# A change to a kernel

A Trainium2 kernel in raw Bass. Each change is traced through the code before it is run; then its result is given, and at the end why.

## The inputs

From the reference program:

~~~python
D_MODEL = 1024
BATCH = 1
SEQ = 1024
DEPTH = 2
DEC_BATCH = 8
DEC_SEQ = 1
PAST_LEN = 256
PAGE_SIZE = 128
N_MIXERS = 2
N_A_LAYERS = (DEPTH + 1) // 2
N_B_LAYERS = DEPTH // 2
WINDOWS = (128, 512, 2048)
DILATIONS = (1, 4, 16)
N_GROUPS = 3
A_HEADS = 8
A_HEAD_DIM = 64
A_BLOCK = 128
R_HEADS = 4
R_QK_DIM = D_MODEL // R_HEADS
R_V_DIM = 2 * R_QK_DIM
R_CHUNK = 128
FFN_HIDDEN = ((8 * D_MODEL + 3 * 256 - 1) // (3 * 256)) * 256
ROPE_THETA = 10000.0
EPS = 1e-6
kernel_name = "dilated_window_retention_hybrid_step"
_drawn_inputs = setup_inputs
def setup_inputs(seed: int = 0) -> dict:
    key = jax.random.key(seed)
    ks = jax.random.split(key, 24)
    f32 = jnp.float32
    def nrm(k, shape, scale):
        return scale * jax.random.normal(k, shape, f32)
    a_width = A_HEADS * A_HEAD_DIM
    r_in = R_HEADS * (2 * R_QK_DIM + 2 * R_V_DIM)
    return {
        "x_prompt": nrm(ks[0], (BATCH, SEQ, D_MODEL), 1.0),
        "x_sample": nrm(ks[1], (DEC_BATCH, DEC_SEQ, D_MODEL), 1.0),
        "cache_kv_g0": nrm(ks[2], (N_A_LAYERS, DEC_BATCH, min(WINDOWS[0], PAST_LEN), 2, A_HEADS, A_HEAD_DIM), 1.0),
        "cache_kv_g1": nrm(ks[3], (N_A_LAYERS, DEC_BATCH, min(WINDOWS[1], PAST_LEN), 2, A_HEADS, A_HEAD_DIM), 1.0),
        "cache_kv_g2": nrm(ks[4], (N_A_LAYERS, DEC_BATCH, min(WINDOWS[2], PAST_LEN), 2, A_HEADS, A_HEAD_DIM), 1.0),
        "state_retention": nrm(ks[5], (N_B_LAYERS, DEC_BATCH, R_HEADS, R_QK_DIM, R_V_DIM), 1.0),
        "mix_norm": 1.0 + nrm(ks[6], (DEPTH, D_MODEL), 0.1),
        "ffn_norm": 1.0 + nrm(ks[7], (DEPTH, D_MODEL), 0.1),
        "a_w_qkv": nrm(ks[8], (N_A_LAYERS, D_MODEL, N_GROUPS * 3 * a_width), D_MODEL ** -0.5),
        "a_q_norm": 1.0 + nrm(ks[9], (N_A_LAYERS, N_GROUPS, A_HEAD_DIM), 0.1),
        "a_k_norm": 1.0 + nrm(ks[10], (N_A_LAYERS, N_GROUPS, A_HEAD_DIM), 0.1),
        "a_w_o": nrm(ks[11], (N_A_LAYERS, a_width, D_MODEL), a_width ** -0.5),
        "r_w_in": nrm(ks[12], (N_B_LAYERS, D_MODEL, r_in), D_MODEL ** -0.5),
        "r_out_norm": 1.0 + nrm(ks[13], (N_B_LAYERS, R_HEADS, R_V_DIM), 0.1),
        "r_w_o": nrm(ks[14], (N_B_LAYERS, R_HEADS * R_V_DIM, D_MODEL), (R_HEADS * R_V_DIM) ** -0.5),
        "f_w_gate": nrm(ks[15], (DEPTH, D_MODEL, FFN_HIDDEN), D_MODEL ** -0.5),
        "f_w_up": nrm(ks[16], (DEPTH, D_MODEL, FFN_HIDDEN), D_MODEL ** -0.5),
        "f_w_down": nrm(ks[17], (DEPTH, FFN_HIDDEN, D_MODEL), FFN_HIDDEN ** -0.5),
    }
def setup_inputs(seed=0):
    import zlib
    import numpy as np
    out = dict(_drawn_inputs(seed))
    spreads = {}
    factors = {'a_q_norm': 2.956}
    for name, (base, spread) in spreads.items():
        noise = np.random.default_rng([zlib.crc32(name.encode()), seed]).standard_normal(out[name].shape)
        drawn = base * np.exp(spread * noise) if base else spread * noise
        out[name] = __import__('jax').numpy.asarray(drawn.astype(out[name].dtype))
    for name, factor in factors.items():
        out[name] = (out[name] * factor).astype(out[name].dtype)
    return out
~~~

## The kernel

This version passes the check below. Parts that the changes do not touch are left out, as marked.

~~~python
from contextlib import ExitStack
import concourse.bass as bass
from concourse import mybir
F32 = mybir.dt.float32
F32R = mybir.dt.float32r
ALU = mybir.AluOpType
ACT = mybir.ActivationFunctionType
AX = mybir.AxisListType
P = 128
D = 1024
KC = D // P
NS, NP = 8, 1024
T = NS + NP
# ... lines 14 to 18 left out
G, H, DH = 3, 8, 64
AW = H * DH
RH, RQ, RV = 4, 256, 512
# ... lines 22 to 27 left out
RS = 4
# ... lines 29 to 34 left out
J_FFN1 = J_RO + RH * RO_J
U_QKV = 0
U_WO = U_QKV + 6 * G
U_FFN0 = U_WO + 3
U_R1 = U_FFN0 + 3 * FG
U_RO = U_R1 + 6 * RH
U_FFN1 = U_RO + 3 * RH
UNITS = U_FFN1 + 3 * FG
AU = G * NP // P
M_ORDER = (1, 2, 0, 3, 4, 5, 6, 7, 8)
PAIRS = 3 * G
TILES = PAIRS * MT
QB, RW = 3, 3
AT_PIECES = [2 if a // 8 == 2 else 1 for a in range(AU)]
AT_PREV = [1 <= a < 8 or 8 <= a < 16 and a % 2 == 1 for a in range(AU)]
QS = 4
HEAD_ORDER = (2, 4, 3, 5, 0, 6, 1, 7)
TURN_ORDER = (1, 2, 0, 3)
# ... lines 53 to 63 stand in the diff
    return (ch + RS - 1) % RS
def tile_done(n):
    return 2 * MT * (n // MT) + 6 * (n % MT // 3) + n % 3 + 4
def tile_stores(n):
    return 4 if M_ORDER[n % MT] == 0 else 1
def stores_to(n, b):
    return sum(tile_stores(x) for x in range(b, n, QB))
def r_stores_to(n, b):
    return sum(4 if x == 6 + M_ORDER.index(0) else 1 for x in range(b, n, RW))
def r_stored(h, n):
    b = n % RW
    return h * (16 * r_stores_to(27, b)) + 16 * (r_stores_to(n, b) + 1)
def tile_columns(m):
    return 0 if m == 0 else NS + P * (m - 1)
def trunk(nc, x, w, c, kv_cache, state_in, y, kv_p, kv_s, ret_p, ret_s, scratch):
    qkv_dram, acc_dram, q_dram, k_dram, v_dram, g_dram = scratch
    ctx = ExitStack()
    def sb(name, shape, dt=F32, scope=None):
        return (scope or ctx).enter_context(nc.sbuf_tensor(name, shape, dt))
# ... lines 83 to 93 left out
    ident = sb("ident", [P, P])
# ... lines 95 to 133 left out
    sb("top_hidden", [P, 4 * T], scope=top)
    gt = sb("gt", [P, 3, TS], scope=top)
    ur = sb("ur", [P, 3, TS], scope=top)
    A = ExitStack()
    hH = sb("hH", [P, KC, T], F32R, A)
    hL = sb("hL", [P, KC, T], F32R, A)
    B = ExitStack()
    xs0 = sb("xs0", [P, KC, NS], scope=B)
    B.close()
    sq = sb("sq", [P, 4, TS], scope=A)
    acc = sb("acc", [P, T], scope=A)
    rt = sb("rt", [P, TG, TS], scope=A)
    A.close()
    A = ExitStack()
    bS = sb("bS", [P, 2, NS, H], scope=A)
    bl = sb("bl", [NS * H, 4], scope=A)
    B = ExitStack()
# ... lines 151 to 163 stand in the diff
    B2 = ExitStack()
    cb = sb("cb", [P, CS, G, H, DH + 2], scope=B2)
    cw = sb("cw", [P, 2, G, H], scope=B2)
    cm = sb("cm", [P, 4, H], scope=B2)
    cp = sb("cp", [P, AW], scope=B2)
    bV = sb("bV", [P, NS, 2, AW], scope=B2)
    B2.close()
    B.close()
    B = ExitStack()
    bP = sb("bP", [NS * H, 2 * P], scope=B)
    bM = sb("bM", [P, NS, NS * H], scope=B)
    bT = sb("bT", [P, 2, NS, NS * H], scope=B)
    bD = sb("bD", [P, AW // 2], scope=B)
    bE = sb("bE", [P, 2, NS], scope=B)
    bA = sb("bA", [P, AW // 2], scope=B)
    B.close()
    A.close()
# ... lines 181 to 212 left out
    ps = ctx.enter_context(nc.psum_tensor("ps", [P, 8, 512], F32))
# ... lines 214 to 238 left out
    s_done, s_masked, m_ready, p_ready = sem("s_done"), sem("s_masked"), sem("m_ready"), sem("p_ready")
    p_turned, pt_ready, pt_ready2, pv_done, acc_ready = (sem(n) for n in ("p_turned", "pt_ready", "pt_ready2", "pv_done", "acc_ready"))
# ... lines 241 to 278 left out
    def tok(t):
        return slice(t * TS, (t + 1) * TS)
# ... lines 281 to 284 left out
    with nc.Block() as block:
        @block.gpsimd
        def _(pool):
# ... lines 288 to 295 left out
            def square_sums(n):
                for x in range(TG):
                    for k in range(1, KC):
# ... lines 299 to 301 left out
                        if k == 1:
                            pool.tensor_tensor(out, sq[:, (a - 1) % 4, :], sq[:, a % 4, :], ALU.add).then_inc(sq_used, 2)
                        else:
                            pool.wait_ge(sq_used, a)
                            pool.tensor_tensor(out, out, sq[:, a % 4, :], ALU.add).then_inc(sq_used, 1)
# ... lines 307 to 342 left out
            with pool.Fori(0, RH) as h:
                load(h, 0, first)
                load(h, 1, first)
                for ch in range(8):
                    pool.wait_ge(rsq_ready, h * 8 + (ch + 1))
                    pool.tensor_tensor(rsq[:, 0:2, :], rsq[:, 0:2, :], rsq[:, 2:4, :], ALU.add).then_inc(rsq_half, 1)
                    pool.wait_ge(rsq_half, h * 8 + (ch + 1))
                    pool.tensor_tensor(rsq[:, 0, :], rsq[:, 0, :], rsq[:, 1, :], ALU.add).then_inc(rsq_added, 1)
# ... lines 351 to 356 left out
        def _(sp):
# ... lines 358 to 361 left out
            for dst, src in ((small[:, :], c["small"]), (ident[:, :], c["ident"]),
                             (ropeC[:, :, :], c["ropeC"]), (ropeS[:, :, :], c["ropeS"]), (qkg[:, :, :], c["qkg"])):
                sp.dma_start(dst, src).then_inc(const_loaded, 16)
            sp.dma_start(xT[:, :, tok(2)], x[:, :, tok(2)]).then_inc(x_loaded[2], 16)
            for r, m in enumerate(M_ORDER):
                if r >= 3:
                    sp.wait_ge(row_sum, r - 2)
                for part in ([slice(32 * j, 32 * j + 32) for j in range(4)] if m == 0 else [slice(0, P)]):
                    rows = slice(0, 32) if m == 0 else slice(tile_columns(m), tile_columns(m) + P)
                    sp.dma_start(xr[part, r % 3, :], c["x_rows"][rows, :]).then_inc(xr_loaded[r % 3], 16)
            def pieces(src, a):
                g, i = a // 8, a % 8
                if g == 0:
                    return [(slice(0, P), src[i * P:(i + 1) * P, :])]
                if g == 1:
                    return [(slice(0, P), src.rearrange("(l r) n -> r l n", r=4)[i // 2, i % 2 * P:(i % 2 + 1) * P, :])]
                by_residue = src.rearrange("(l r) n -> r l n", r=16)
                return [(slice(q * 64, (q + 1) * 64), by_residue[2 * i + q, :, :]) for q in range(2)]
            def at_load(a, tensors, loaded):
                for s in tensors:
                    for part, src in pieces(qkv_dram[a // 8, s, NS:T, :], a):
                        sp.dma_start(qkv[part, unit_slot(a), s, :], src).then_inc(loaded[a % QS], 16)
            qk_tiles = 0
            for n in range(TILES):
                pp, m, b = n // MT, M_ORDER[n % MT], n % QB
                if n == TILES - MT:
# ... lines 388 to 392 left out
                    sp.dma_start(maskP[:, :], c["maskP"]).then_inc(table_loaded, 16)
# ... lines 394 to 406 left out
            sp.dma_start(maskD[:, :], c["maskD"]).then_inc(table_loaded, 16)
            def cache_rows(b, s):
                cols = slice(s * AW, (s + 1) * AW)
                return ((slice(0, P), 0, kv_cache[0][b, :, cols]),
                        (slice(0, 64), 1, kv_cache[1][b, :, cols].rearrange("(l r) n -> l r n", r=4)[:, 0, :]),
                        (slice(64, 80), 1, kv_cache[2][b, :, cols].rearrange("(l r) n -> l r n", r=16)[:, 0, :]),
                        (slice(80, 83), 1, qkv_dram[:, 1 + s, b, :]))
            def sample_load(b):
                if b >= 2:
                    sp.wait_ge(b_scored, b - 1)
                for part, tl, src in cache_rows(b, 0):
                    sp.dma_start(bK[part, b % 2, tl, :], src).then_inc(b_loaded[b % 2], 16)
                for part, tl, g in ((slice(0, P), 0, 0), (slice(0, 64), 1, 1), (slice(64, 80), 1, 2)):
# ... lines 420 to 429 left out
            for a in range(AU):
                sp.wait_ge(acc_ready, a + 1)
                for part, dst in pieces(acc_dram[a // 8], a):
                    sp.dma_start(dst, al[part, a % 2, :, :].rearrange("p h n -> p (h n)")).then_inc(acc_stored[a % 2], 16)
                if 1 <= a and a + QS - 1 < AU:
                    at_load(a + QS - 1, (2,), av_loaded)
                if a + QS < AU:
# ... lines 437 to 446 left out
            def cb_load(m):
                rows = slice(C_ORDER[m] * P, (C_ORDER[m] + 1) * P)
                sp.dma_start(cb[:, m % CS, :, :, :].rearrange("p g h n -> p g (h n)"),
                             acc_dram[:, rows, :].rearrange("g p n -> p g n")).then_inc(cb_loaded[m % CS], 16)
            def bv_load(b):
                for part, tl, src in cache_rows(b, 1):
                    sp.dma_start(bV[part, b, tl, :], src).then_inc(bv_loaded[b // 2], 16)
# ... lines 454 to 503 left out
            def chunk_load(h, ch):
                k, c_ = ch % RS, chunk_slot(ch)
                head = bass.ds(h, 1)
                cols = slice(NS + ch * P, NS + (ch + 1) * P)
# ... lines 508 to 585 left out
        def _(act):
            def cut_hi(u, jobs, i=0, per_u=0, per_j=0):
# ... lines 588 to 591 left out
                act.activation(wH[:, s, :], raw[:, s, :], ACT.Copy).then_inc(hi_ready[s], 1)
            def norm(n, x):
                t = T_ORDER[x] if n else x
                for k in range(KC):
                    if n or k == 0:
                        x_final(act, n, x, k)
                    act.activation(hH[:, k, tok(t)], xT[:, k, tok(t)], ACT.Copy, scale=gains[:, n, k:k + 1]).then_inc(h_hi, 1)
# ... lines 599 to 610 left out
            act.activation(tokn[:, 0, 0:1], ones[:, 0:1], ACT.Copy)
            act.wait_ge(x_loaded[0], 32)
            for k in range(KC):
# ... lines 614 to 619 left out
                if k < 4:
                    hi = act.activation(wH[:, 0, k * AW:(k + 1) * AW], raw[:, 0, k * AW:(k + 1) * AW], ACT.Copy)
                if k == 3:
                    hi.then_inc(hi_ready[0], 1)
                act.activation(hH[:, k, tok(0)], xT[:, k, tok(0)], ACT.Copy, scale=gains[:, 0, k:k + 1]).then_inc(h_hi, 1)
# ... lines 625 to 631 left out
            for n in range(TILES):
# ... lines 633 to 655 left out
                        act.activation(rq[:, k, 0:heads], ss[:, k, 0:heads], ACT.Sqrt, bias=tokn[:, 0, m:m + 1], scale=1.0 / DH).then_inc(root_q, 1)
                    qk_tiles += 1
                else:
                    if n == 2 * MT:
                        act.wait_ge(tok_ready, 1)
                    act.wait_ge(stored[n % QB], 16 * (stores_to(n, n % QB) + 1))
                    act.activation(ot[:, n % QB, 0:heads * DH], ps[:, b, 0:heads * DH], ACT.Copy, scale=tokn[:, 2, m:m + 1]).then_inc(drained[b], 1)
                if n == MT - 1:
                    act.activation(tokn[:, 3, :], tokn[:, 0, :], ACT.Sqrt, scale=1.0 / EPS).then_inc(tok_root, 1)
            for b in range(QB):
                act.wait_ge(stored[b], 16 * (stores_to(TILES, b) + 1))
            for b in range(NB):
                act.sem_inc(drained[b], G * QKV_J // NB - len(range(b, TILES, NB)))
            def queries(f):
                act.wait_ge(q_turned, f + 1)
                if f:
                    act.wait_ge(s_done, 2 * f)
# ... lines 673 to 679 stand in the diff
                q = TURN_ORDER[n]
                act.wait_ge(p_turned, 4 * a + n + 1)
                src = ps[:, 7, :].rearrange("p (x h t) -> p x h t", x=2, h=2)
# ... lines 683 to 689 stand in the diff
                exps(a, EXP_ORDER[4 * half:4 * half + 4])
            queries(0)
            queries(1)
            exps_half(0, 0)
            exps_half(0, 1)
            for a in range(AU):
                turned_odd(a, 1)
                turned_odd(a, 3)
                if a + 2 < AU:
                    queries(a + 2)
                if a + 1 < AU:
                    exps_half(a + 1, 0)
                    exps_half(a + 1, 1)
            act.wait_ge(b_step, 2)
            act.activation(bP[:, 0:211], bP[:, 0:211], ACT.Exp, bias=bl[:, 0:1], accum_out=bl[:, 1:2]).then_inc(b_exp, 1)
            cut_hi(U_WO + 2, J_WO)
            def tile_exp(m):
# ... lines 707 to 709 left out
            for m in range(NP // P):
                act.wait_ge(c_step, 4 * m + 4)
                for hh in range(H):
                    part = cb[:, m % CS, 2, hh, 0:DH]
                    mult = act.activation(part, part, ACT.Copy, scale=cw[:, m % 2, 2, hh:hh + 1])
# ... lines 715 to 717 left out
                if m:
                    act.wait_ge(co_turned, m)
                    cols = slice(NS + C_ORDER[m - 1] * P, NS + (C_ORDER[m - 1] + 1) * P)
                    act.activation(oH[:, :, cols], ps[:, 6, :].rearrange("p (c t) -> p c t", c=4), ACT.Copy).then_inc(o_hi, 1)
            act.wait_ge(co_turned, NP // P)
            cols = slice(NS + C_ORDER[-1] * P, NS + (C_ORDER[-1] + 1) * P)
            act.activation(oH[:, :, cols], ps[:, 6, :].rearrange("p (c t) -> p c t", c=4), ACT.Copy).then_inc(o_hi, 1)
            act.wait_ge(b_out, 1)
            act.activation(oH[:, :, 0:NS], ps[:, 7, 0:4 * NS].rearrange("p (c t) -> p c t", c=4), ACT.Copy).then_inc(o_hi, 1)
# ... lines 727 to 753 left out
            def r1_head(h, first):
# ... lines 755 to 767 left out
                for v, m in enumerate(M_ORDER):
# ... lines 769 to 772 left out
                    width = P if m == 0 else RV
                    act.wait_ge(job_done, h * R1_J + (J_R1 + 12 + tile_done(v)))
                    act.wait_ge(rstored[n % RW], r_stored(h, n))
                    act.activation(rw[:, n % RW, 0:width], ps[:, v % NB, 0:width], ACT.Copy, scale=tokn[:, 2, m:m + 1])\
                        .then_inc(v_ready, 1)
                    n += 1
                for u in range(2):
                    unit_cut(4 + u)
                    for q in range(6):
# ... lines 782 to 787 left out
                        act.activation(rw[:, n % RW, 0:TS], rw[:, n % RW, 0:TS], ACT.Copy,
# ... lines 789 to 792 left out
            def ro_head(h, last):
                act.wait_ge(head_loaded, h * 48 + 48)
                def y_cut(ch):
                    act.wait_ge(y_ready, h * 8 + (ch + 1))
                    act.activation(yH[:, :, NS + ch * P:NS + (ch + 1) * P], ry[:, ch % 2, :, :], ACT.Copy).then_inc(y_hi, 1)
                def z_scale(b):
                    act.wait_ge(z_loaded[b % RS], h * (32 * NS // RS) + 32 * (b // RS + 1))
                    act.activation(zS[:, b % RS, :, :], zS[:, b % RS, :, :], ACT.Copy, scale=g1).then_inc(z_scaled, 1)
# ... lines 801 to 803 left out
                for ch in range(8):
                    k = ch % 2
                    act.wait_ge(k_up, h * 8 + (ch + 1))
                    act.activation(kd[:, k, :, :], ps[:, 0, 0:2 * P].rearrange("p (f d) -> p f d", f=2), ACT.Copy,
# ... lines 808 to 818 left out
                    act.activation(state[:, :, :], ps[:, 2:4, :], ACT.Copy, scale=grow[ch]).then_inc(st_ready, 2)
# ... lines 820 to 832 left out
                act.activation(zo[:, :], ps[:, 7, 0:P], ACT.Copy, scale=zl[:, 2:3]).then_inc(zo_ready, 1)
                act.wait_ge(zy_step, h + 1)
                act.activation(yH[:, :, 0:NS], zy[:, :, :], ACT.Copy).then_inc(zy_hi, 1)
# ... lines 836 to 851 left out
        def _(pe):
# ... lines 853 to 857 left out
            def token_sums():
                for m in range(MT):
                    c0 = tile_columns(m)
                    for p0, p1 in [(0, P)] if m else [(32 * j, 32 * j + 32) for j in range(4)]:
                        mm = pe.matmul(ps[p0:p1, 6, 2 * m:2 * m + 2], acc[:, c0:c0 + p1 - p0], ones[:, 0:2], start=True, stop=True)
                mm.then_inc(ms_done, 1)
# ... lines 864 to 866 left out
            def passes(out, lhs, rhs, base=None):
                n = len(lhs)
                for k in range(n):
                    if base is not None:
                        pe.wait_ge(h_lo, base + k + 1)
                    for q, (a, b) in enumerate(((0, 0), (0, 1), (1, 0))):
                        mm = pe.matmul(out, lhs[k][a], rhs[k][b], start=(k == 0 and q == 0), stop=(k == n - 1 and q == 2))
                return mm
# ... lines 875 to 877 left out
            def tile_part(s, part, m, b, xs, base=None):
                c0 = tile_columns(m)
                if m == 0:
                    for kc in range(part * 4, part * 4 + 4):
                        for j in range(4):
                            mm = pe.matmul(ps[32 * j:32 * j + NS, b, 0:P], xs[:, kc, :], raw[:, s, kc % 4 * AW + j * P:kc % 4 * AW + (j + 1) * P],
                                           start=(kc == 0), stop=(kc == KC - 1))
                    return mm
                for kc in range(part * 4, part * 4 + 4):
# ... lines 887 to 890 left out
                    for q, (x_, w_) in enumerate(((hH, wH), (hH, wL), (hL, wH))):
                        mm = pe.matmul(ps[:, b, :], x_[:, kc, c0:c0 + P], w_[:, s, kc % 4 * AW:(kc % 4 + 1) * AW],
                                       start=(kc == 0 and q == 0), stop=(kc == KC - 1 and q == 2))
                return mm
# ... lines 895 to 930 left out
            def turn(f):
                k = f % QS
                pe.wait_ge(aqk_loaded[k], 32 * sum(AT_PIECES[k:f + 1:QS]))
                if f:
                    pe.wait_ge(ak_ready, f)
                for p in range(4):
                    mm = pe.transpose(ps[:, 1, p * P:(p + 1) * P], qkv[:, unit_slot(f), 1, p * P:(p + 1) * P], ident[:, :])
                mm.then_inc(k_turned, 1)
                if f:
                    pe.wait_ge(aq_ready, f)
                for p in range(4):
                    mm = pe.transpose(ps[:, 0, p * P:(p + 1) * P], qkv[:, unit_slot(f), 0, p * P:(p + 1) * P], ident[:, :])
                mm.then_inc(q_turned, 1)
            def scores(f):
                pe.wait_ge(aq_ready, f + 1)
                pe.wait_ge(ak_ready, f + 1)
                if f:
                    pe.wait_ge(s_masked, 4 * f)
                for n, x in enumerate(HEAD_ORDER):
# ... lines 950 to 958 stand in the diff
                q = TURN_ORDER[n]
                pe.wait_ge(p_ready, 8 * a + 2 * n + 2)
# ... lines 961 to 969 stand in the diff
                halves = (0, 1) if AT_PREV[a] else (1,)
                pe.wait_ge(av_loaded[k], 16 * sum(AT_PIECES[k:a + 1:QS]))
                if a + 1 < AU:
                    pe.wait_ge(s_masked, 4 * (a + 1) + 3)
                for n, q in enumerate(TURN_ORDER):
# ... lines 975 to 980 stand in the diff
                                           start=(hf == halves[0]), stop=(hf == 1))
                mm.then_inc(pv_done, 1)
            for b in range(NB):
                pe.wait_ge(drained[b], drain(J_WO - NB + b))
            turn(0)
            scores(0)
            turn(1)
            for a in range(AU):
                if a + 1 < AU:
                    scores(a + 1)
                for n in range(4):
                    turn_p(a, n)
                if a + 2 < AU:
                    turn(a + 2)
                values(a)
            pe.wait_ge(b_scored, NS)
            pe.wait_ge(acc_ready, AU)
            pe.transpose(ps[0:64, 3, 0:P], bS[:, 0, :, :].rearrange("p b h -> p (b h)"), ident[:, :])
            pe.transpose(ps[0:64, 3, P:P + 83], bS[0:83, 1, :, :].rearrange("p b h -> p (b h)"), ident[0:83, 0:83]).then_inc(b_turned, 1)
            pe.wait_ge(b_step, 4)
            pe.transpose(ps[:, 4, 0:64], bP[:, 0:P], ident[0:64, 0:64])
            pe.transpose(ps[0:83, 4, 64:128], bP[:, P:P + 83], ident[0:64, 0:64]).then_inc(b_pturned, 1)
            def combined(m):
# ... lines 1004 to 1006 left out
                for p in range(4):
                    mm = pe.transpose(ps[:, 6, p * P:(p + 1) * P], cp[:, p * P:(p + 1) * P], ident[:, :])
                mm.then_inc(co_turned, 1)
# ... lines 1010 to 1012 left out
                for rows, tl in ((slice(0, P), 0), (slice(0, 83), 1)):
                    for half in range(2):
                        mm = pe.matmul(ps[64 * half:64 * half + 64, 7, 0:AW // 2], bT[rows, tl, m, :], bV[rows, m, tl, half * (AW // 2):(half + 1) * (AW // 2)],
                                       start=(m == 0 and tl == 0), stop=(m == NS - 1 and tl == 1))
                if m == NS - 1:
                    mm.then_inc(b_pv, 1)
            def mixed(n):
# ... lines 1020 to 1025 left out
                if n == 14:
                    pe.wait_ge(b_diag, 1)
                    for p in range(4):
                        mm = pe.matmul(ps[:, 7, p * NS:(p + 1) * NS], bA[:, p % 2 * P:(p % 2 + 1) * P], bE[:, p // 2, :], start=True, stop=True)
                    mm.then_inc(b_out, 1)
# ... lines 1031 to 1099 left out
            def ro_head(h, last):
                for q in range(NB):
                    pe.wait_ge(drained[q], free(J_RO + q, h, RO_J))
                def keys(ch):
                    k = ch % RS
                    pe.wait_ge(r_loaded[k], h * (64 * 8 // RS) + 64 * (ch // RS + 1))
                    pe.wait_ge(kd_ready, h * 8 + (ch + 1))
                    c_ = chunk_slot(ch)
                    for f in range(2):
                        mm = pe.transpose(ps[:, 0, f * P:(f + 1) * P], rkT[:, c_, f, :], ident[:, :])
                    mm.then_inc(k_up, 1)
                    pe.wait_ge(sT_ready, h * 8 + (ch + 1))
                    for f in range(2):
                        mm = pe.matmul(ps[:, 1, 0:P], rkT[:, c_, f, :], rqT[:, c_, f, :], start=(f == 0), stop=(f == 1))
                    mm.then_inc(rs_done, 1)
# ... lines 1115 to 1119 left out
                def samples(b):
# ... lines 1121 to 1124 left out
                    for f in range(2):
                        for j in range(4):
                            mm = pe.matmul(ps[32 * j:32 * j + 32, 7, 0:P], zm[:, f, b, :], zS[:, b % RS, f, j * P:(j + 1) * P],
                                           start=(b == 0 and f == 0), stop=(b == NS - 1 and f == 1))
                    mm.then_inc(z_read, 1)
                keys(0)
                for ch in range(8):
# ... lines 1132 to 1143 left out
                    for f in range(2):
                        mm = pe.matmul(ps[:, 2 + f, :], kd[:, k, f, :], rv[:, chunk_slot(ch), :], start=(ch == 0), stop=True, skip_group_check=True)
                    mm.then_inc(up_done, 1)
                    pe.wait_ge(sT_ready, h * 8 + (ch + 2))
                    for e in range(4):
                        mm = pe.matmul(ps[:, 4 + k, e * P:(e + 1) * P], rv[:, chunk_slot(ch), e * P:(e + 1) * P], sT[:, k, :],
                                       start=(ch == 0), stop=True, skip_group_check=True)
                    mm.then_inc(ro_done, 1)
                    if ch < 7:
                        keys(ch + 1)
# ... lines 1154 to 1156 left out
                def before(n):
# ... lines 1158 to 1168 left out
                    if n == 5:
# ... lines 1170 to 1172 left out
                        pe.transpose(ps[:, 6, 0:P], zo[:, :], ident[:, :]).then_inc(zo_turned, 1)
# ... lines 1174 to 1183 left out
        def _(dve):
            tt, ts, stt = dve.tensor_tensor, dve.tensor_scalar, dve.scalar_tensor_tensor
            def cut_lo(u, i=0, per_u=0):
                s = u % SLOTS
                dve.wait_ge(hi_ready[s], hi_ready_at(u, i, per_u))
                tt(wL[:, s, :], raw[:, s, :], wH[:, s, :], ALU.subtract).then_inc(lo_ready[s], 1)
# ... lines 1190 to 1211 left out
            def samples_scaled(part):
                k4 = slice(part * 4, part * 4 + 4)
                tt(xs0[:, k4, :], xT[:, k4, 0:NS], gains[:, 0, k4].rearrange("p (k a) -> p k a", a=1).broadcast_to([P, 4, NS]), ALU.mult)
            def block_low(u, k):
                cols = slice(k * AW, (k + 1) * AW)
                return tt(wL[:, u, cols], raw[:, u, cols], wH[:, u, cols], ALU.subtract)
# ... lines 1218 to 1243 left out
            for n in range(TILES):
# ... lines 1245 to 1249 left out
                if n < MT:
                    dve.wait_ge(row_sum, n + 1)
                    for row, times in ((0, 1.0), (1, 64.0)):
                        ts(tokn[:, row, m:m + 1], tokn[:, 3, m:m + 1], times * EPS / D, times * EPS * EPS, ALU.mult, ALU.add)\
# ... lines 1254 to 1257 left out
                if pp % 3 == 2:
                    continue
# ... lines 1260 to 1263 left out
                for h in range(heads):
                    stt(out=qn[:, h, :], in0=ps[:, b, h * DH:(h + 1) * DH], scalar=ri[:, k, h:h + 1],
                        in1=qkg[:, pp // 3 * 2 + pp % 3, :], op0=ALU.mult, op1=ALU.mult)\
                        .then_inc(drained[b] if h == heads - 1 else rope_step, 1)
                steps += heads
                dve.wait_ge(rope_step, steps)
                dve.wait_ge(drained[b], n // NB + 2)
                tt(qc[:, 0:heads, :], qn[:, 0:heads, :], ropeC[:, m:m + 1, :].broadcast_to([P, heads, DH]), ALU.mult).then_inc(rope_step, 1)
                for a in range(2):
                    tt(qs[:, 0:heads, a * 32:(a + 1) * 32], qn[:, 0:heads, (1 - a) * 32:(2 - a) * 32],
                       ropeS[:, m:m + 1, a * 32:(a + 1) * 32].broadcast_to([P, heads, 32]), ALU.mult).then_inc(rope_step, 1)
                steps += 3
                dve.wait_ge(rope_step, steps)
                dve.wait_ge(stored[n % QB], 16 * (stores_to(n, n % QB) + 1))
                tt(ot[:, n % QB, 0:heads * DH].rearrange("p (h d) -> p h d", h=heads), qc[:, 0:heads, :], qs[:, 0:heads, :], ALU.add)\
                    .then_inc(rope_done, 1)
                qk_tiles += 1
            def keys(f):
# ... lines 1282 to 1303 stand in the diff
                dve.wait_ge(p_turned, 4 * a + n + 1)
                src = ps[:, 6, :].rearrange("p (x h t) -> p x h t", x=2, h=2)
# ... lines 1306 to 1312 stand in the diff
                    dve.tensor_reduce(bS[0:n, tl, b, :], bK[0:n, b % 2, tl, :].rearrange("p (h d) -> p h d", h=H), AX.X, ALU.add)\
                        .then_inc(done, 1)
            dve.wait_ge(table_loaded, 16)
            keys(0)
            for half in range(2):
                masked(0, half)
                maxima(0, half)
            keys(1)
            for a in range(AU):
                if a + 1 < AU:
                    masked(a + 1, 0)
# ... lines 1324 to 1335 stand in the diff
                    sample_scores(a - 1)
            def low_o(m):
                dve.wait_ge(o_hi, m + 1)
                cols = slice(NS + C_ORDER[m] * P, NS + (C_ORDER[m] + 1) * P)
                tt(oL[:, :, cols], ps[:, 6, :].rearrange("p (c t) -> p c t", c=4), oH[:, :, cols], ALU.subtract).then_inc(o_lo, 1)
            def weights(m):
                c_, k = m % CS, m % 2
                dve.wait_ge(cb_loaded[c_], 16 * (m // CS + 1))
                tt(cm[:, 0, :], cb[:, c_, 0, :, DH], cb[:, c_, 1, :, DH], ALU.min).then_inc(c_max, 1)
                dve.wait_ge(c_max, 3 * m + 1)
                tt(cm[:, 1, :], cm[:, 0, :], cb[:, c_, 2, :, DH], ALU.min).then_inc(c_max, 1)
                dve.wait_ge(c_max, 3 * m + 2)
                tt(cw[:, k, :, :], cm[:, 1:2, :].broadcast_to([P, G, H]), cb[:, c_, :, :, DH], ALU.subtract).then_inc(c_max, 1)
            def normed_weights(m):
                c_, k, n = m % CS, m % 2, 4 * m
                dve.wait_ge(cw_exp, 2 * m + 1)
                tt(cb[:, c_, :, :, DH], cw[:, k, :, :], cb[:, c_, :, :, DH + 1], ALU.mult).then_inc(c_step, 1)
                dve.wait_ge(c_step, n + 1)
                dve.tensor_reduce(cm[:, 2, :], cb[:, c_, :, :, DH].rearrange("p g h -> p h g"), AX.X, ALU.add).then_inc(c_step, 1)
# ... lines 1355 to 1357 left out
                tt(cw[:, k, :, :], cw[:, k, :, :], cm[:, 3:4, :].broadcast_to([P, G, H]), ALU.mult).then_inc(c_step, 1)
# ... lines 1359 to 1362 left out
            dve.tensor_reduce(bl[:, 0:1], bP[:, 0:211], AX.X, ALU.max, negate=True).then_inc(b_step, 1)
# ... lines 1364 to 1369 left out
            for tl, n in ((0, P), (1, 83)):
                tt(bT[0:n, tl, :, :], ps[0:n, 4, tl * 64:(tl + 1) * 64].rearrange("p (a c) -> p a c", a=1).broadcast_to([n, NS, 64]),
                   bM[0:n, :, :], ALU.mult).then_inc(b_masked, 1)
            def combine(m):
# ... lines 1374 to 1377 left out
                for g in range(2):
                    tt(cb[:, c_, g, :, 0:DH], cb[:, c_, g, :, 0:DH],
                       cw[:, k, g, :].rearrange("p (h a) -> p h a", a=1).broadcast_to([P, H, DH]), ALU.mult)\
# ... lines 1381 to 1384 left out
                tt(cb[:, c_, 0, :, 0:DH], cb[:, c_, 0, :, 0:DH], cb[:, c_, 1, :, 0:DH], ALU.add).then_inc(cm_done, 1)
# ... lines 1386 to 1389 left out
                tt(cp[:, :].rearrange("p (hp par d) -> p par hp d", hp=4, par=2),
                   cb[:, c_, 0, :, 0:DH].rearrange("p (par hp) d -> p par hp d", par=2),
                   cb[:, c_, 2, :, 0:DH].rearrange("p (par hp) d -> p par hp d", par=2), ALU.add).then_inc(co_ready, 1)
            def out_drain(j0, n, i=0, per_j=0):
# ... lines 1394 to 1396 left out
                tt(xT[:, d, tok(t)], ps[:, j % NB, 0:TS], xT[:, d, tok(t)], ALU.add).then_inc(drained[j % NB], 1)
# ... lines 1398 to 1419 left out
            tt(bA[:, :], ps[:, 7, 0:AW // 2], bD[:, :], ALU.mult).then_inc(b_diag, 1)
# ... lines 1421 to 1423 left out
            tt(oL[:, :, 0:NS], ps[:, 7, 0:4 * NS].rearrange("p (c t) -> p c t", c=4), oH[:, :, 0:NS], ALU.subtract).then_inc(o_lo, 1)
# ... lines 1425 to 1427 left out
            def ffn_turn(i, j0, u0, n=None, n_next=None, last=False):
                cut_lo(u0 + 2, i, 3)
                h0 = 6 * FG * (j0 == J_FFN1)
                def hidden(p):
# ... lines 1432 to 1435 left out
                    tt(ur[:, p % 3, :], ur[:, p % 3, :], gt[:, p % 3, :], ALU.mult).then_inc(us_ready, 1)
# ... lines 1437 to 1439 left out
                    tt(hidL[:, f, tok(t)], ur[:, p % 3, :], hidH[:, f, tok(t)], ALU.subtract).then_inc(hid_ready, 1)
                for p in range(6):
# ... lines 1442 to 1451 left out
                    tt(gt[:, p % 3, :], ps[:, jg % NB, 0:TS], rt[:, t, :], ALU.mult).then_inc(drained[jg % NB], 1)
                    dve.wait_ge(job_done, i * FFN_J + (ju + 1))
                    tt(ur[:, p % 3, :], ps[:, ju % NB, 0:TS], rt[:, t, :], ALU.mult).then_inc(drained[ju % NB], 1)
# ... lines 1455 to 1458 left out
                for x, t in enumerate(T_ORDER):
                    for d in range(KC):
# ... lines 1461 to 1463 left out
                        tt(xT[:, d, tok(t)], ps[:, j % NB, 0:TS], xT[:, d, tok(t)], ALU.add).then_inc(drained[j % NB], 1)
# ... lines 1465 to 1471 left out
            def r1_head(h, first):
                n = 0
                for u, scale in ((0, 1.0), (1, RQ ** -0.5)):
                    cut_lo(U_R1 + u + 2, h, 6)
                    for x, t in enumerate(T_ORDER):
                        if first and u == 0 and x == 1:
                            tt(xs2[:, :, :], xT[:, :, 0:NS], gains[:, 2, :].rearrange("p (k a) -> p k a", a=1).broadcast_to([P, KC, NS]),
# ... lines 1479 to 1481 left out
                        if first and u == 0:
                            recip(2, x)
                            dve.wait_ge(table_loaded, 16 * 8)
                            tt(cosR[:, tok(t)], cosR[:, tok(t)], rt[:, t, :], ALU.mult).then_inc(turned_scaled, 1)
                            tt(sinR[:, tok(t)], sinR[:, tok(t)], rt[:, t, :], ALU.mult).then_inc(turned_scaled, 1)
# ... lines 1487 to 1499 left out
                        tt(rw[:, n % RW, 0:TS], un[:, 0, :], un[:, 1, :], ALU.subtract).then_inc(rrope_step, 1)
# ... lines 1501 to 1503 left out
                        tt(rw[:, n % RW, TS:2 * TS], un[:, 2, :], un[:, 3, :], ALU.add).then_inc(rrope_done, 1)
# ... lines 1505 to 1510 left out
                for u in range(2, 6):
                    cut_lo(U_R1 + u + 2, h, 6)
                    if u < 4:
                        continue
                    for q in range(6):
# ... lines 1516 to 1519 left out
                        tt(rw[:, n % RW, 0:TS], ps[:, jj % NB, 0:TS], rt[:, T_ORDER[q // 2], :], ALU.mult).then_inc(drained[jj % NB], 1)
# ... lines 1521 to 1523 left out
            def ro_head(h, last):
                dve.wait_ge(head_loaded, h * 48 + 48)
                def y_rest(ch):
# ... lines 1527 to 1531 left out
                    tt(ry[:, k, :, :], ps[:, 4 + k, :].rearrange("p (e t) -> p e t", e=4),
                       rr[:, k, :].rearrange("p (a t) -> p a t", a=1).broadcast_to([P, 4, P]), ALU.mult).then_inc(rstep, 1)
                    dve.wait_ge(rstep, n + 2)
                    tt(ry[:, k, :, :], ry[:, k, :, :], rg[:, chunk_slot(ch), :, :], ALU.mult).then_inc(y_ready, 1)
                def y_low(ch):
                    dve.wait_ge(y_hi, h * 8 + (ch + 1))
                    cols = slice(NS + ch * P, NS + (ch + 1) * P)
                    tt(yL[:, :, cols], ry[:, ch % 2, :, :], yH[:, :, cols], ALU.subtract).then_inc(y_lo, 1)
                def turn(ch):
                    dve.wait_ge(r_loaded[ch % RS], h * (64 * 8 // RS) + 64 * (ch // RS + 1))
                    tt(qd[:, ch % 2, :, :], rqT[:, chunk_slot(ch), :, :], qdec[:, :].rearrange("p (a t) -> p a t", a=1).broadcast_to([P, 2, P]), ALU.mult).then_inc(qd_ready, 1)
                def z_add(b):
                    dve.wait_ge(z_scaled, h * NS + (b + 1))
                    for f in range(2):
                        stt(out=zS[:, b % RS, f, :], in0=zV[:, b % RS, :], scalar=zq[:, 1, f, b:b + 1], in1=zS[:, b % RS, f, :],
                            op0=ALU.mult, op1=ALU.add).then_inc(z_new, 1)
                turn(0)
                for ch in range(8):
                    k = ch % 2
                    dve.wait_ge(rs_done, h * 8 + (ch + 1))
                    tt(sT[:, k, :], ps[:, 1, 0:P], dmask[:, :], ALU.mult).then_inc(sT_ready, 1)
                    if ch < 2:
                        turn(ch + 1)
                    if ch == 0:
                        dve.wait_ge(zqg_loaded, h * 48 + 48)
                        dve.wait_ge(table_loaded, 16 * 10)
                        for f in range(2):
                            for r in range(4):
                                mm = tt(zm[:, f, :, r * NS:(r + 1) * NS], zq[:, 0, f, :].rearrange("p (a b) -> p b a", a=1).broadcast_to([P, NS, NS]),
                                        eye[:, :, r, :], ALU.mult)
                            mm.then_inc(zm_ready, 1)
# ... lines 1563 to 1584 left out
                tt(zy[:, :, :], ps[:, 6, 0:P].rearrange("p (e r) -> p e r", e=4)[:, :, 0:NS], zg[:, :, :], ALU.mult).then_inc(zy_step, 1)
                dve.wait_ge(zy_hi, h + 1)
                tt(yL[:, :, 0:NS], zy[:, :, :], yH[:, :, 0:NS], ALU.subtract).then_inc(zy_lo, 1)
# ... lines 1588 to 1638 left out
    assert n == UNITS
    return out
def tables():
    import numpy as np
    f = np.float32
    def angles(pos, half):
        inv = (10000.0 ** (-np.arange(half, dtype=f) / f(half)).astype(np.float64)).astype(f)
        ang = (pos.astype(f)[:, None] * inv[None, :]).astype(f).astype(np.float64)
        return np.cos(ang).astype(f), np.sin(ang).astype(f)
    pos = np.concatenate([np.full(NS, 256), np.arange(NP)])
    out = {}
    cos, sin = angles(pos, DH // 2)
    cols = np.stack([np.arange(P) % 32] + [tile_columns(m) + np.arange(P) for m in range(1, MT)], 1)
    out["ropeC"] = np.concatenate([cos[cols], cos[cols]], -1)
    out["ropeS"] = np.concatenate([-sin[cols], sin[cols]], -1)
    cos, sin = angles(pos, RQ // 2)
    out["cosR"], out["sinR"] = cos.T, sin.T
# ... lines 1656 to 1662 stand in the diff
    chunks = np.arange(NP // P)
    decay = np.zeros((RH, P, 1 + 2 * len(chunks)))
    decay[:, :, 0] = np.exp(lg)[:, None]
    decay[:, :, 1:9] = np.exp((P - 1.0 - i)[None, :, None] * lg[:, None, None] - P * (chunks + 1.0) * lg[:, None, None])
    decay[:, :, 9:] = np.exp(P * (chunks + 1.0) * lg[:, None])[:, None]
    out["decay"] = decay
    rel = (i[None, None, :] - i[None, :, None]).astype(np.float64)
    out["dmask"] = np.where(rel >= 0, np.exp(np.maximum(rel, 0) * lg[:, None, None]), 0.0)
    out["qdec"] = np.broadcast_to(np.exp((i + 1.0)[None, :] * lg[:, None])[:, None], (RH, P, P))
    out["eye"] = np.broadcast_to(np.stack([np.eye(NS)] + 3 * [np.zeros((NS, NS))], 1)[None], (P, NS, 4, NS))
    out["gsel"] = i[:, None] % 32 == i[None, :] % 32
    b, h = np.arange(NS * H) // H, np.arange(NS * H) % H
    out["blockmask"] = np.broadcast_to((b[None, :] == np.arange(NS)[:, None])[None], (P, NS, NS * H))
    diagonal = h[:, None] == np.arange(AW)[None, :] // DH
    out["diagmask"] = np.concatenate([diagonal[:, :AW // 2], diagonal[:, AW // 2:]], 0)
    select = b[:, None] == np.arange(NS)[None, :]
    out["select"] = np.stack([np.concatenate([select, 0 * select], 0), np.concatenate([0 * select, select], 0)], 1)
    return {k: np.ascontiguousarray(v, dtype=f) for k, v in out.items()}
def kernel(x_prompt, x_sample, cache_kv_g0, cache_kv_g1, cache_kv_g2, state_retention,
# ... lines 1682 to 1705 left out
    c["qkg"] = given("qkg", np.broadcast_to(qk[None], (P, 2 * G, DH)))
# ... lines 1707 to 1720 left out
    rows = r["y"].transpose(1, 0, 2).reshape(D, T).T
    out = [rows[NS:][None], rows[:NS][:, None]]
# ... lines 1723 to 1728 left out
~~~

## The check

Each version is built for the chip and then run in the instruction-level simulator with its race detector on. The run must end, and the outputs must be finite and agree with the reference within bounds. A version can fail by a data race, a semaphore race, a deadlock, NaN or inf, wrong values, a read of memory that it has not written, or a refusal by the build. The simulator fills memory that was never written with NaN and refuses most reads of bytes that still belong to an earlier tile.

## Change 1, to the kernel above

~~~diff
--- before.py
+++ after.py
@@ -53,11 +53,18 @@
 EXP_ORDER = (2, 3, 4, 5, 0, 1, 6, 7)
 T_ORDER = (1, 2, 0)
 C_ORDER = (2, 3, 4, 5, 6, 7, 0, 1)
+OWN = (slice(0, DH), slice(DH, P))
 OUT_TILES = [(0, 1, 2), (3, 4, 5), (6, 7)]
 def free(j, i=0, per=0):
     return i * (per // NB) + (j // NB + 1)
 def drain(j, i=0, per=0):
     return i * (per // NB) + (j // NB + 2)
+def residues(a):
+    return a >= 16
+def key_columns(a):
+    if residues(a):
+        return slice(P, P + DH)
+    return slice(0 if AT_PREV[a] else P, 2 * P)
 def unit_slot(a):
     return QS - 1 - a % QS
 def chunk_slot(ch):
@@ -151,13 +158,13 @@
     bK = sb("bK", [P, 2, 2, AW], scope=B)
     bQ = sb("bQ", [P, 2, 2, AW], scope=B)
     B2 = ExitStack()
-    maskD = sb("maskD", [P, P], scope=B2)
+    maskD = sb("maskD", [P, DH], scope=B2)
     aq = sb("aq", [P, 4, P], scope=B2)
     ak = sb("ak", [P, 2, 4, P], scope=B2)
     sc = sb("sc", [P, 2, H, 2 * P], scope=B2)
     pt = sb("pt", [P, H, 2, P], scope=B2)
     al = sb("al", [P, 2, H, DH + 2], scope=B2)
-    sb("pad_attention", [P, 460], scope=B2)
+    sb("pad_attention", [P, 524], scope=B2)
     qkv = sb("qkv", [P, QS, 3, AW], scope=B2)
     maskP = sb("maskP", [P, 2 * P], scope=B2)
     B2.close()
@@ -673,7 +680,7 @@
                 act.activation(aq[:, :, :], ps[:, 0, :].rearrange("p (c t) -> p c t", c=4), ACT.Copy).then_inc(aq_ready, 1)
             def exps(f, xs):
                 for x in xs:
-                    w_ = sc[:, f % 2, x, (0 if AT_PREV[f] else P):2 * P]
+                    w_ = sc[:, f % 2, x, key_columns(f)]
                     act.activation(w_, w_, ACT.Exp, bias=al[:, f % 2, x, DH:DH + 1],
                                    accum_out=al[:, f % 2, x, DH + 1:DH + 2]).then_inc(p_ready, 1)
             def turned_odd(a, n):
@@ -683,7 +690,8 @@
                 if AT_PREV[a]:
                     act.activation(pt[:, 2 * q:2 * q + 2, :, :], src, ACT.Copy).then_inc(pt_ready2, 1)
                 else:
-                    act.activation(pt[:, 2 * q:2 * q + 2, 1, :], src[:, :, 1, :], ACT.Copy).then_inc(pt_ready2, 1)
+                    w = DH if residues(a) else P
+                    act.activation(pt[:, 2 * q:2 * q + 2, 1, 0:w], src[:, :, 1, 0:w], ACT.Copy).then_inc(pt_ready2, 1)
             act.wait_ge(table_loaded, 16)
             def exps_half(a, half):
                 act.wait_ge(m_ready, 2 * a + half + 1)
@@ -950,9 +958,14 @@
                     rows = slice(x // 4 * DH, (x // 4 + 1) * DH)
                     if n == 4 and f >= 2:
                         pe.wait_ge(acc_ready, f - 1)
-                    for hf in ((0, 1) if AT_PREV[f] else (1,)):
-                        mm = pe.matmul(ps[:, 2 + x // 2, (x % 2) * 256 + hf * P:(x % 2) * 256 + (hf + 1) * P],
-                                       aq[rows, x % 4, :], ak[rows, (f + 1 + hf) % 2, x % 4, :], start=True, stop=True)
+                    if residues(f):
+                        for own in OWN:
+                            mm = pe.matmul(ps[own, 2 + x // 2, (x % 2) * 256 + P:(x % 2) * 256 + P + DH],
+                                           aq[rows, x % 4, own], ak[rows, f % 2, x % 4, own], start=True, stop=True)
+                    else:
+                        for hf in ((0, 1) if AT_PREV[f] else (1,)):
+                            mm = pe.matmul(ps[:, 2 + x // 2, (x % 2) * 256 + hf * P:(x % 2) * 256 + (hf + 1) * P],
+                                           aq[rows, x % 4, :], ak[rows, (f + 1 + hf) % 2, x % 4, :], start=True, stop=True)
                     if n in (3, 7):
                         mm.then_inc(s_done, 1)
             def turn_p(a, n):
@@ -961,9 +974,14 @@
                 if a or n >= 2:
                     pe.wait_ge((pt_ready, pt_ready2)[n % 2], 2 * a + n // 2)
                 for x in (2 * q, 2 * q + 1):
-                    for hf in ((0, 1) if AT_PREV[a] else (1,)):
-                        mm = pe.transpose(ps[:, 6 + n % 2, (x % 2) * 256 + hf * P:(x % 2) * 256 + (hf + 1) * P],
-                                          sc[:, a % 2, x, hf * P:(hf + 1) * P], ident[:, :])
+                    if residues(a):
+                        for own in OWN:
+                            mm = pe.matmul(ps[own, 6 + n % 2, (x % 2) * 256 + P:(x % 2) * 256 + P + DH],
+                                           sc[own, a % 2, x, P:P + DH], ident[own, own], start=True, stop=True)
+                    else:
+                        for hf in ((0, 1) if AT_PREV[a] else (1,)):
+                            mm = pe.transpose(ps[:, 6 + n % 2, (x % 2) * 256 + hf * P:(x % 2) * 256 + (hf + 1) * P],
+                                              sc[:, a % 2, x, hf * P:(hf + 1) * P], ident[:, :])
                 mm.then_inc(p_turned, 1)
             def values(a):
                 k = a % QS
@@ -975,6 +993,11 @@
                     pe.wait_ge((pt_ready, pt_ready2)[n % 2], 2 * a + n // 2 + 1)
                     for x in (2 * q, 2 * q + 1):
                         hd = 2 * (x % 4) + x // 4
+                        if residues(a):
+                            for own in OWN:
+                                mm = pe.matmul(ps[own, 2, x * DH:(x + 1) * DH], pt[own, x, 1, 0:DH],
+                                               qkv[own, unit_slot(a), 2, hd * DH:(hd + 1) * DH], start=True, stop=True)
+                            continue
                         for hf in halves:
                             mm = pe.matmul(ps[:, 2, x * DH:(x + 1) * DH], pt[:, x, hf, :],
                                            qkv[:, unit_slot(a - 1 + hf), 2, hd * DH:(hd + 1) * DH],
@@ -1282,22 +1305,23 @@
                 dve.wait_ge(k_turned, f + 1)
                 dve.tensor_copy(ak[:, f % 2, :, :], ps[:, 1, :].rearrange("p (c t) -> p c t", c=4)).then_inc(ak_ready, 1)
             def masked(f, half):
-                w0 = 0 if AT_PREV[f] else P
-                mask = maskD[:, :] if f >= 16 else maskP[:, w0:2 * P]
+                keys_in = key_columns(f)
+                width = keys_in.stop - keys_in.start
+                mask = maskD[:, :] if residues(f) else maskP[:, keys_in]
                 if f == 16 and half == 0:
                     dve.wait_ge(table_loaded, 32)
                 dve.wait_ge(s_done, 2 * f + half + 1)
                 for q in TURN_ORDER[2 * half:2 * half + 2]:
-                    tt(sc[:, f % 2, 2 * q:2 * q + 2, w0:2 * P], ps[:, 2 + q, :].rearrange("p (x w) -> p x w", x=2)[:, :, w0:2 * P],
-                       mask.rearrange("p (x w) -> p x w", x=1).broadcast_to([P, 2, 2 * P - w0]), ALU.add).then_inc(s_masked, 1)
+                    tt(sc[:, f % 2, 2 * q:2 * q + 2, keys_in], ps[:, 2 + q, :].rearrange("p (x w) -> p x w", x=2)[:, :, keys_in],
+                       mask.rearrange("p (x w) -> p x w", x=1).broadcast_to([P, 2, width]), ALU.add).then_inc(s_masked, 1)
             def maxima(f, half):
-                k, w0 = f % 2, 0 if AT_PREV[f] else P
+                k = f % 2
                 if half == 0:
                     dve.wait_ge(acc_stored[k], 16 + 16 * sum(AT_PIECES[k:f:2]))
                 dve.wait_ge(s_masked, 4 * f + 2 * half + 2)
                 for q in TURN_ORDER[2 * half:2 * half + 2]:
                     x = slice(2 * q, 2 * q + 2)
-                    mx = dve.tensor_reduce(al[:, k, x, DH:DH + 1], sc[:, k, x, w0:2 * P], AX.X, ALU.max, negate=True)
+                    mx = dve.tensor_reduce(al[:, k, x, DH:DH + 1], sc[:, k, x, key_columns(f)], AX.X, ALU.max, negate=True)
                 mx.then_inc(m_ready, 1)
             def turned_even(a, n):
                 q = TURN_ORDER[n]
@@ -1306,7 +1330,8 @@
                 if AT_PREV[a]:
                     dve.tensor_copy(pt[:, 2 * q:2 * q + 2, :, :], src).then_inc(pt_ready, 1)
                 else:
-                    dve.tensor_copy(pt[:, 2 * q:2 * q + 2, 1, :], src[:, :, 1, :]).then_inc(pt_ready, 1)
+                    w = DH if residues(a) else P
+                    dve.tensor_copy(pt[:, 2 * q:2 * q + 2, 1, 0:w], src[:, :, 1, 0:w]).then_inc(pt_ready, 1)
             def sample_scores(b):
                 for tl, n, done in ((0, P, b_red), (1, 83, b_scored)):
                     dve.wait_ge(b_prod, 2 * b + tl + 1)
@@ -1324,12 +1349,19 @@
                 turned_even(a, 0)
                 if a + 1 < AU:
                     masked(a + 1, 1)
-                turned_even(a, 2)
-                if a + 2 < AU:
-                    keys(a + 2)
-                if a + 1 < AU:
+                if a + 1 < AU and residues(a + 1):
                     maxima(a + 1, 0)
+                    turned_even(a, 2)
                     maxima(a + 1, 1)
+                    if a + 2 < AU:
+                        keys(a + 2)
+                else:
+                    turned_even(a, 2)
+                    if a + 2 < AU:
+                        keys(a + 2)
+                    if a + 1 < AU:
+                        maxima(a + 1, 0)
+                        maxima(a + 1, 1)
                 dve.wait_ge(pv_done, a + 1)
                 dve.tensor_copy(al[:, a % 2, :, 0:DH], ps[:, 2, :].rearrange("p (x d) -> p x d", x=H)).then_inc(acc_ready, 1)
                 if 1 <= a <= NS:
@@ -1656,7 +1688,7 @@
     i = np.arange(P)
     ok_self = i[None, :] <= i[:, None]
     out["maskP"] = np.where(np.concatenate([i[None, :] >= i[:, None], ok_self], 1), 0.0, -1e38)
-    out["maskD"] = np.where(ok_self & (i[None, :] // 64 == i[:, None] // 64), 0.0, -1e38)
+    out["maskD"] = np.where(i[None, 0:64] <= i[:, None] % 64, 0.0, -1e38)
     out["ident"] = np.eye(P)
     lg = np.log1p(-np.exp2(-5.0 - np.arange(RH))).astype(f).astype(np.float64)
     out["small"] = np.broadcast_to([EPS, 64 * EPS], (P, 2))
~~~

### Trace

1. The diff, hunk by hunk.
 - Helpers: `OWN`, `residues(a)` (a >= 16), and `key_columns(a)`, which gives columns 128:192 for residue units.
 - Space: `maskD` [P,128] becomes [P,64] and the pad 460 becomes 524, so `aq`, `ak`, `sc`, `pt`, `al` move.
 - `exps`: narrower `sc` range.
 - `turned_odd`: `pt[..., 1, 0:64]` from bank 7.
 - `scores`: two 64x64 matmuls per head, banks 2-5.
 - `turn_p`: the transpose becomes matmuls against `ident[own, own]`, banks 6-7.
 - `values`: two matmuls per head into bank 2.
 - `masked`, `maxima`, `turned_even`: narrower ranges.
 - DVE main loop: new order when a+1 >= 16.
 - `tables`: new maskD of shape (128, 64).

2. Space. Words in B2 before: maskD 128, aq 512, ak 1024, sc 4096, pt 2048, al 1056, pad 460, total 9324. After: 64+512+1024+4096+2048+1056+524 = 9324. `qkv` and `maskP` keep their addresses. The five moved buffers shift down 64 words: aq 64-576, ak 576-1600, sc 1600-5696, pt 5696-7744, al 7744-8800.

3. Does the shift make a later overlay meet a buffer it did not meet before? `cb` has slots of 3*8*66 = 1584 words from offset 0. Slot 0 ends at 1584: it met maskD, aq, ak, and still does, since `sc` now begins at 1600. Slot 1 (1584-3168) meets ak's tail and sc[0], before and after. Slot 2 meets both sc halves. The value of `CS` is left out. For CS = 4, `bV` starts at 6928: row 0 (to 7952) meets pt and al[0], row 1 (to 8976) both al halves and the pad, as before. CS = 3 puts `bV` at 5344; row 2 (7392-8416) meets pt, al[0], al[1] in both layouts. The overlay sets are unchanged, so waits keyed to those buffers still cover them.

4. Mask and geometry. Unit 16 has g = 2, and `pieces` puts residue 2i on partitions 0-63 and 2i+1 on 64-127, 64 rows each (1024/16). Keys of the other residue were wholly masked before, so dropping them changes no probability. The new mask `i[None, 0:64] <= i[:, None] % 64` is causal inside each residue: query partition 70 admits keys 0-6. `mask.rearrange(...).broadcast_to([P, 2, 64])` matches the output [P,2,64]. The DRAM declaration of `c["maskD"]` is left out; the printed source and tile both measure 128x64.

5. Scores, f = 16, n = 0, x = 2: rows 0:64, out `ps[own, 3, 128:192]`, lhsT `aq[0:64, 2, own]`, rhs `ak[0:64, 0, 2, own]`. M = 64 queries of the residue, N = 64 keys, both operands on the same partitions. The old `ak` index for hf = 1 was (f+2)%2 = f%2, the same slot. Head 3 writes bank 3 at 384:448. `masked` reads 128:192 of each 256 group, all written on all 128 partitions. Row tiles: heads 0-3 (rows 0:64) use banks 2 and 3, heads 4-7 use banks 4 and 5, so no bank receives two row tiles.

6. Turn, a = 16, n = 0, q = 1: out `ps[own, 6, x%2*256+128 : +64]`, lhsT `sc[own, 0, x, 128:192]`, rhs `ident[own, own]`. Out[j, i] = sc[i, j] within the residue: partition = key, column = query. `ident[64:128, 64:128]` is an identity block. Every `sc` element read was written by `masked` and exponentiated, finite or 0, so no NaN enters through the sum. Operands are float32, and the output is float32 PSUM.

7. Question: two row tiles (partitions 0 and 64) now write one bank back to back. Do they collide? The Trainium skill's PSUM page quotes AWS as forbidding different row tiles in one bank at once, but measures collision per bank x 32-partition quadrant. Here row tile 0 writes partitions 0-63 and row tile 64 writes 64-127: quadrants {0,1} against {2,3}. These are disjoint. The same holds in `values`. Going by the measured rule this closes, though the quoted wording is stricter; it stays the riskiest access.

8. Copies: `src[:, :, 1, 0:w]` with w = 64 reads columns 128:192 of each group, exactly those written. `pt[:, 2q:2q+2, 1, 0:64]` is filled on all partitions. `values`: lhsT `pt[own, x, 1, 0:DH]` is K = keys, M = queries; rhs is `qkv[own, slot, 2, ...]` for the same residue's keys, old index a-1+1 = a. Output `ps[own, 2, x*64:...]`. Eight heads by two halves fill 512 columns on 128 partitions, so the `al` copy reads nothing stale. Each is start and stop, so a cleared bit of another head loses nothing. `continue` leaves `mm` set for `pv_done`.

9. Completion: the increments sit on the last matmul of each group. The skill's TensorE page states that matmuls complete in program order, tiled ones included, so `s_done`, `p_turned` and `pv_done` still cover the first halves.

10. DVE order, a = 15: masked(16,0), turned_even(15,0), masked(16,1), maxima(16,0), turned_even(15,2), maxima(16,1), keys(17). Is there a cycle? maxima(16,0) waits `acc_stored[0]` for the even units in 0..14; unit 14's `acc_ready` rose in DVE iteration 14. SP's left-out waits between stores cannot be read, but the units they serve lie behind. masked(16,1) needs scores(16), whose n = 4 wait is `acc_ready` >= 15, already met. PE then does turn_p(15,0..3): n = 2 waits pt_ready >= 31, given by turned_even(15,0); n = 3 waits on ACT's turned_odd(15,1). turn(17) waits `ak_ready` 17, from keys(16) in iteration 14. keys(17) waits `k_turned` 18, which depends on none of the DVE steps delayed before it. values(15) needs turned_even(15,2), ahead of keys(17) on DVE. No loop.

11. Later trips. a = 22: keys(24) is skipped as a+2 = AU. a = 23: a+1 = 24 fails, the else branch runs only turned_even(23,2). Increment counts are unchanged: s_masked 4 per unit, m_ready 2, p_ready 8. Does keys(a+2) still overwrite `ak[a%2]` only after its readers? `k_turned` a+3 follows scores(a+1) on PE.

12. Does the moved maxima(a+1,0) meet an older reader of `al`? It writes slot (a+1)%2, held by unit a-1, whose store is awaited by the `acc_stored` wait inside it; ACT's accumulate on unit a-1 precedes that unit's p_ready, which its values needed. The wait travelled with the call. `s_masked` >= 4f+2 and 4f+4 still precede the two reductions.

13. Weighing: geometry, counts, waits and overlays all close on printed lines. The riskiest new access is the pair of row tiles into banks 6, 7 and 2, closed by `ps[own, ...]` holding them to disjoint quadrants. The expected outcome is a pass.

Verdict before the run: it passes the check (chance of passing: 82 in 100).

### Result

The version passed the check. It also gave the right result on a Trainium2 chip.

## Why change 1 passed

A near version failed with a data race:

~~~text
RaceCondition: Single-core race (core 0)
READ(xs0) without proper synchronization with prior op WRITE(qkv) that updates aqk_loaded1 to 16, but this READ only waited on aqk_loaded1 >= 0. The prior op is SDMA packets on HWDGE queue of SP (qSPDynamicHW) engines 0,1,2,3,4,5,6,7,8,9,10,11,12,13,14,15 (#121 on engine 0).
Prior Instruction I-757 :  SP DMACopy out=[dt.float32@qkv_set+3072:[[6144, 128], [1, 512]]] in=[dt.float32@qkv_rows_set+69632:[[512, 128], [1, 512]]] queue=qSPDynamicHW mode=Copy oob_is_err=True cce_op=AluOpType.bypass single_packet=False ant_dge_precooked=True  update:S[aqk_loaded1]+=16
[cut]
~~~

From that version to this one:

~~~diff
--- before.py
+++ after.py
@@ -165,5 +165,5 @@
     pt = sb("pt", [P, H, 2, P], scope=B2)
     al = sb("al", [P, 2, H, DH + 2], scope=B2)
-    sb("pad_attention", [P, 460], scope=B2)
+    sb("pad_attention", [P, 524], scope=B2)
     qkv = sb("qkv", [P, QS, 3, AW], scope=B2)
     maskP = sb("maskP", [P, 2 * P], scope=B2)
~~~

Shrinking `maskD` from 128 to 64 words frees 64 words below `qkv`. The line `sb("pad_attention", [P, 524], scope=B2)` gives them back: 64+512+1024+4096+2048+1056+524 = 9324 words, as before. So `qkv` keeps its address.

That address matters because `xs0` (64 words) is older data under `qkv`. From the base of scope A, `xs0` starts after `hH` and `hL`, at 2*8256 = 16512. With no padding counted, `qkv` starts at 128+4+2048+2048+9324 = 13552. `xs0` then covers words 2960 to 3024 of `qkv`, wholly inside slot 1's third tensor.

With 460 the near version put `qkv` 64 words lower, so `xs0` covered words 3024 to 3088 and crossed 3072. Word 3072 is slot 2, first tensor, and `unit_slot(1)` is 2. The message names exactly that write: `qkv_set+3072`, updating `aqk_loaded1`, against a read of `xs0`. The reader is likely the sample-tile matmul in `tile_part`, which takes `xs[:, kc, :]`; the message does not name it. The waits before those loads are left out.

The rule comes from the message: an engine's access to bytes another tile's DMA on the SP queue writes must wait for it or precede it by a semaphore.

The trace in hindsight. The forecast was right. Step 2 decided it: equal totals of 9324 and "`qkv` and `maskP` keep their addresses". It did not say what that protects: step 3 tested only later overlays (`cb`, `bV`), and `xs0`, the earlier tenant under `qkv`, was not examined. Step 13 ranked the row tiles in banks 6, 7 and 2 as the riskiest access, while the near run broke on the pad.



Step 13's "all close on printed lines" does claim more than the steps showed: step 3 worked without the value of `CS`, and step 10 without SP's waits between stores. The simulator result settles those doubts for this build. Step 7's doubt, the quoted row-tile wording against the measured bank and quadrant rule, is supported by the separate correct run on the chip.

To carry over. When a buffer in a hand-laid overlay shrinks, add up the words below the next DMA-loaded buffer and check which earlier tenant its slots then cover, since the waits fit one particular overlap.
